# A change to a kernel

A Trainium2 kernel in raw Bass. Each change is traced through the code before it is run; then its result is given, and at the end why.

## The inputs

From the reference program:

~~~python
D_MODEL = 1024
BATCH = 1
SEQ = 512
DEPTH = 1
DEC_BATCH = 1
DEC_SEQ = 1024
PAST_LEN = 128
A_WIDTH = D_MODEL
A_GROUPS = 8
A_GROUP_CH = A_WIDTH // A_GROUPS
CHUNK = 128
HEAD_DIM = 128
N_Q_HEADS = D_MODEL // HEAD_DIM
N_KV_HEADS = 2
WINDOW = 128
BLOCK = 128
ROPE_THETA = 10000.0
Q_W = N_Q_HEADS * HEAD_DIM
KV_W = N_KV_HEADS * HEAD_DIM
IN_W = 2 * A_WIDTH + Q_W + 2 * KV_W + 2 * D_MODEL
SPLITS = (A_WIDTH, 2 * A_WIDTH, 2 * A_WIDTH + Q_W, 2 * A_WIDTH + Q_W + KV_W,
          2 * A_WIDTH + Q_W + 2 * KV_W, 2 * A_WIDTH + Q_W + 2 * KV_W + D_MODEL)
N_GROUPS = 4
EXPERTS_PER_GROUP = 8
N_EXPERTS = N_GROUPS * EXPERTS_PER_GROUP
TOP_K = 2
D_EXPERT = 512
MOE_BLOCK = 128
EPS = 1e-6
NEG = -1e30
kernel_name = "hybrid_sgmlp_swa_hmoe_encoder"
_drawn_inputs = setup_inputs
def setup_inputs(seed: int = 0) -> dict:
    key = jax.random.key(seed)
    ks = jax.random.split(key, 24)
    f32 = jnp.float32
    L = DEPTH
    def nrm(k, shape, scale):
        return jax.random.normal(k, shape, f32) * scale
    def gain(k, shape):
        return 1.0 + 0.01 * jax.random.normal(k, shape, f32)
    return {
        "x_prompt": nrm(ks[0], (BATCH, SEQ, D_MODEL), 1.0),
        "x_sample": nrm(ks[1], (DEC_BATCH, DEC_SEQ, D_MODEL), 1.0),
        "norm_mix_g": gain(ks[2], (L, D_MODEL)),
        "w_in": nrm(ks[3], (L, D_MODEL, IN_W), D_MODEL ** -0.5),
        "norm_v_g": gain(ks[4], (L, A_WIDTH)),
        "w_spatial": nrm(ks[5], (L, A_GROUPS, CHUNK, CHUNK), CHUNK ** -0.5),
        "b_spatial": 1.0 + nrm(ks[6], (L, A_GROUPS, CHUNK), 0.02),
        "q_norm_g": gain(ks[7], (L, HEAD_DIM)),
        "k_norm_g": gain(ks[8], (L, HEAD_DIM)),
        "sink": nrm(ks[9], (L, N_Q_HEADS), 0.5),
        "w_proj_a": nrm(ks[10], (L, A_WIDTH, D_MODEL), A_WIDTH ** -0.5),
        "w_proj_b": nrm(ks[11], (L, Q_W, D_MODEL), Q_W ** -0.5),
        "w_out": nrm(ks[12], (L, D_MODEL, D_MODEL), D_MODEL ** -0.5),
        "norm_ffn_g": gain(ks[13], (L, D_MODEL)),
        "w_router_group": nrm(ks[14], (L, D_MODEL, N_GROUPS), D_MODEL ** -0.5),
        "b_router_group": nrm(ks[15], (L, N_GROUPS), 0.01),
        "w_router_expert": nrm(ks[16], (L, D_MODEL, N_EXPERTS), D_MODEL ** -0.5),
        "b_router_expert": nrm(ks[17], (L, N_EXPERTS), 0.01),
        "w_gate_e": nrm(ks[18], (L, N_EXPERTS, D_MODEL, D_EXPERT), D_MODEL ** -0.5),
        "w_up_e": nrm(ks[19], (L, N_EXPERTS, D_MODEL, D_EXPERT), D_MODEL ** -0.5),
        "w_down_e": nrm(ks[20], (L, N_EXPERTS, D_EXPERT, D_MODEL), D_EXPERT ** -0.5),
    }
def setup_inputs(seed=0):
    import zlib
    import numpy as np
    out = dict(_drawn_inputs(seed))
    spreads = {}
    factors = {'norm_mix_g': 2.896,
     'norm_v_g': 4.546,
     'b_spatial': 3.83,
     'q_norm_g': 8.0,
     'k_norm_g': 8.0,
     'sink': 8.0,
     'norm_ffn_g': 2.959,
     'b_router_group': 26.302,
     'b_router_expert': 3.642}
    for name, (base, spread) in spreads.items():
        noise = np.random.default_rng([zlib.crc32(name.encode()), seed]).standard_normal(out[name].shape)
        drawn = base * np.exp(spread * noise) if base else spread * noise
        out[name] = __import__('jax').numpy.asarray(drawn.astype(out[name].dtype))
    for name, factor in factors.items():
        out[name] = (out[name] * factor).astype(out[name].dtype)
    return out
~~~

## The kernel

This version passes the check below. Parts that the changes do not touch are left out, as marked.

~~~python
from contextlib import ExitStack
import numpy as np
import concourse.bass as bass
from concourse import mybir
F32 = mybir.dt.float32
F32R = mybir.dt.float32r
I32 = mybir.dt.int32
ALU = mybir.AluOpType
ACT = mybir.ActivationFunctionType
AX_X = mybir.AxisListType.X
P = 128
D = 1024
KT = D // P
HD = 128
NH, NKV = 8, 2
REP = NH // NKV
S_PROMPT, S_SAMPLE = 512, 1024
T = S_PROMPT + S_SAMPLE
G = 512
NG = T // G
GT = G // P
NT = T // P
N_GROUPS, EPG = 4, 8
NE = N_GROUPS * EPG
DE = 512
CAP = T
MAXB = 2 * T // P + NE
NTAB = MAXB + 8
EPS = 1e-6
NEG = -1e30
BIG = 3e38
U0, V0, Q0, K0, VA0, GA0, GB0 = 0, 1024, 2048, 3072, 3328, 3584, 4608
PANELS = [("w_in", K0, 256), ("w_in", VA0, 256), ("w_in", Q0, 512), ("w_in", Q0 + 512, 512),
# ... lines 34 to 37 left out
PK, PVA, PQ, PGB, PPB, PV, PU, PGA, PPA, POUT = 0, 1, 2, 4, 6, 8, 10, 12, 14, 16
NP = len(PANELS)
NQ = 4
QPG = NP * NQ
NRAW = 3
NU = NH * GT
SCALE = float(HD) ** -0.5
def mixers(nc, a):
    with ExitStack() as ctx:
        base = nc.sbuf_base + (-nc.sbuf_base) % 64
        arena = {"at": base}
        def place(name, shape, dt, at=None):
            size = int(np.prod(shape[1:])) * 4
            if at is None:
                at = arena["at"]
                arena["at"] += size + (-size) % 32
            return nc.alloc_sbuf_tensor_at(name, shape, dt, offset=at)[...], at
# ... lines 55 to 109 left out
        main = [ctx.enter_context(nc.psum_tensor(f"main{i}", [P, 512], F32)) for i in range(4)]
        aux = [ctx.enter_context(nc.psum_tensor(f"aux{i}", [P, 512], F32)) for i in range(4)]
        def sem(name):
            return ctx.enter_context(nc.semaphore(name))
# ... lines 114 to 131 left out
        x2_done, y_out = sem("x2_done"), sem("y_out")
        pool_step, dve_step, settled = sem("pool_step"), sem("dve_step"), sem("settled")
        def quarter(i):
            p, q = divmod(i % QPG, NQ)
            name, c, n = PANELS[p]
            src = a[name][256 * q:256 * q + 256, c:c + n].rearrange("(k p) c -> p k c", p=P)
            buf = raw[i % NRAW][:, 0:2 * n].rearrange("p (k c) -> p k c", k=2)
            return src, buf, w_hi[p % 2][:, 2 * q:2 * q + 2, 0:n], w_lo[p % 2][:, 2 * q:2 * q + 2, 0:n]
        with nc.Block() as block:
            @block.sync
            def _(sp):
                sp.dma_start(ident, a["ident"]).then_inc(const_in, 16)
                sp.dma_start(g_mix, a["norm_mix_g"]).then_inc(const_in, 16)
                for i in range(NRAW):
                    src, buf, _, _ = quarter(i)
                    sp.dma_start(buf, src).then_inc(raw_in[i], 16)
                sp.dma_start(g_v, a["norm_v_g"]).then_inc(const_in, 16)
                for dst, name, n in ((gq, "q_norm_g", HD), (gk, "k_norm_g", HD), (sink, "sink", NH)):
                    sp.dma_start(dst, a[name].to_broadcast([P, n])).then_inc(const_in, 16)
                with sp.Fori(0, NG) as g:
                    for i in range(QPG):
                        sp.wait_ge(w_split, g * QPG + (i + 1))
                        src, buf, _, _ = quarter(i + NRAW)
                        sp.dma_start(buf, src).then_inc(raw_in[(i + NRAW) % NRAW], 16)
                sp.wait_ge(w_split, NG * QPG + 1)
                src, buf, _, _ = quarter(NRAW)
                sp.dma_start(buf, src).then_inc(raw_in[0], 16)
            @block.tensor
            def _(pe):
# ... lines 161 to 167 left out
                def take(b, g, reader, per, n):
                    if last[b] is not None:
                        sem_, per_, n_ = last[b]
                        pe.wait_ge(sem_, g * per_ + n_)
                    last[b] = (reader, per, n)
                    return aux[b]
                def transpose_h(g, k, ahead):
                    bank = take(k % 4, g, hT_done, KT, ahead * KT + k + 1)
                    for t in range(GT):
                        mm = pe.transpose(bank[:, t * P:(t + 1) * P], xn[:, t, k * P:(k + 1) * P], ident)
                    mm.then_inc(hT_ps, 1)
                def transpose_halo(g, ahead):
                    for b in range(2):
                        bank = take(b, g, hx_done, 2, 2 * ahead + b + 1)
                        for k in range(4):
                            c = (4 * b + k) * P
                            mm = pe.transpose(bank[:, k * P:(k + 1) * P], xh[:, c:c + P], ident)
                        mm.then_inc(hx_ps, 1)
# ... lines 186 to 197 left out
                def token_major(bank, stat_hi, stat_lo, p, side=None):
                    n = PANELS[p][2]
                    hi, lo = w_hi[p % 2], w_lo[p % 2]
                    for k in range(KT):
                        pe.matmul(bank[:, 0:n], stat_hi(k), hi[:, k, 0:n], start=(k == 0), stop=False)
                        pe.matmul(bank[:, 0:n], stat_hi(k), lo[:, k, 0:n], start=False, stop=False)
                        mm = pe.matmul(bank[:, 0:n], stat_lo(k), hi[:, k, 0:n], start=False, stop=(k == KT - 1))
                    return mm
# ... lines 206 to 214 left out
                def kT_tile(g, t):
                    pe.wait_ge(head_roped, g * 13 + (t + 1))
                    bank = take(2 + t % 2, g, kT_done, 5, t + 1)
                    for h in range(NKV):
                        mm = pe.transpose(bank[:, h * P:(h + 1) * P], kn[:, t, h * P:(h + 1) * P], ident)
                    mm.then_inc(kT_ps, 1)
                def qT_tile(g, i):
                    pe.wait_ge(head_roped, g * 13 + (5 + i + 1))
                    bank = take(2 + i % 2, g, qT_done, 8, i + 1)
                    for h in range(4):
                        mm = pe.transpose(bank[:, h * P:(h + 1) * P], qn[:, i // GT, i % GT, h * P:(h + 1) * P], ident)
                    mm.then_inc(qT_ps, 1)
# ... lines 227 to 254 left out
                def spatial(g, c):
                    bank = take(c % 4, g, mixed_ready, KT, c + 1)
                    for n in range(GT):
                        mm = pe.matmul(bank[:, n * P:(n + 1) * P], vn[:, n, c * P:(c + 1) * P], wsT[:, c, :],
                                       start=True, stop=True)
                    mm.then_inc(sp_ps, 1)
                first = list(last)
                with pe.Fori(0, NG) as g:
                    for p in range(NP):
# ... lines 264 to 297 left out
                                def side(i, p=p, j=j):
                                    attend(g, 16 * (p - PGB) + 4 * j + i)
# ... lines 300 to 315 left out
                        if p in (PK, PVA):
                            if p == PK:
                                pe.wait_ge(hx_done, g * 2 + 2)
                            bank = take(p, g, *((head_normed, 13, 5) if p == PK else (va_done, 5, 5)))
                            token_major(bank, lambda k: hx_hi[:, k, :], lambda k: hx_lo[:, k, :], p).then_inc(halo_ready, 1)
                        if p == PVA:
                            kT_tile(g, 4)
# ... lines 323 to 385 left out
                def copy_kT(g, t):
                    act.wait_ge(kT_ps, g * 5 + (t + 1))
                    b = 2 + t % 2
                    act.activation(kT[:, :, (t + 1) * P:(t + 2) * P], aux[b][:, 0:2 * P].rearrange("p (h q) -> p h q", h=2),
                                   ACT.Copy).then_inc(kT_done, 1)
                def copy_qT(g, i):
                    act.wait_ge(qT_ps, g * 8 + (i + 1))
                    b, q, t = 2 + i % 2, i // GT, i % GT
                    act.activation(qT[:, 4 * q:4 * q + 4, t * P:(t + 1) * P], aux[b][:].rearrange("p (h q) -> p h q", h=4),
                                   ACT.Copy).then_inc(qT_done, 1)
                def round_a(g, c):
                    act.wait_ge(a_ready, g * KT + (c + 1))
                    act.activation(aT_hi[:, c, :], tmp[c % 2], ACT.Copy).then_inc(a_hi_done, 1)
                def round_m(g, c):
                    act.wait_ge(m_ready, g * KT + (c + 1))
                    act.activation(m_hi[:, c, :], tmp[c % 2], ACT.Copy).then_inc(m_hi_done, 1)
# ... lines 402 to 472 left out
            def _(dve):
                def split_lo(g, i):
                    _, buf, hi, lo = quarter(i)
                    dve.wait_ge(w_hi_done, g * QPG + (i + 1))
                    dve.tensor_tensor(lo, buf, hi.bitcast(F32), ALU.subtract).then_inc(w_split, 1)
                def prep(n, k):
                    if k < 0:
                        dve.wait_ge(rsx_ready, n + 1)
                        for t in range(GT):
                            dve.tensor_scalar(xn[:, t, :], xn[:, t, :], rsx[:, t:t + 1], None, ALU.mult).then_inc(xn_ready, 1)
                        dve.tensor_scalar(xh, xh, rsx[:, 4:5], None, ALU.mult).then_inc(xn_ready, 1)
                    elif k < KT:
                        dve.wait_ge(hT_hi_done, n * KT + (k + 1))
# ... lines 486 to 503 left out
                for k in range(-1, KT + 2):
                    prep(0, k)
                def head_norm(g, i, bank, n, dst):
                    h = n // HD
                    dve.wait_ge(sq_ready, g * 13 + (i + 1))
                    dve.reduce_sum(ssq[:, 0:h], sq[:, 0:n].rearrange("p (h d) -> p h d", h=h), AX_X).then_inc(ssq_ready, 1)
                    dve.wait_ge(rsq_ready, g * 13 + (i + 1))
                    dve.tensor_tensor(dst, bank[:, 0:n].rearrange("p (h d) -> p h d", h=h),
                                      rsq[:, 0:h].unsqueeze(2).to_broadcast([P, h, HD]), ALU.mult).then_inc(head_normed, 1)
# ... lines 513 to 552 left out
                def a_lo(g, c):
                    dve.wait_ge(a_hi_done, g * KT + (c + 1))
                    dve.tensor_tensor(aT_lo[:, c, :], tmp[c % 2], aT_hi[:, c, :].bitcast(F32),
                                      ALU.subtract).then_inc(a_done, 1)
                with dve.Fori(0, NG) as g:
                    for p in range(NP):
# ... lines 559 to 561 left out
                        if p == PU:
                            dve.wait_ge(rsv_ready, g + 1)
                            for t in range(GT):
                                dve.tensor_scalar(vn[:, t, :], vn[:, t, :], rsv[:, t:t + 1], None, ALU.mult).then_inc(vn_ready, 1)
                        for j in range(4):
                            split_lo(g, NQ * (p + 1) + j)
# ... lines 568 to 615 left out
            def _(pool):
                def settle():
                    pool.sem_inc(settled, 1)
                def rms(out, ss, n, width, link):
                    settle()
                    pool.tensor_scalar(out, ss, 1.0 / width, EPS, ALU.mult, ALU.add).then_inc(pool_step, 1)
                    pool.wait_ge(pool_step, link())
                    return pool.tensor_tensor(out, out, half[:, 0:n], ALU.pow)
                counted = {"n": 0, "per": 0}
                def link_at(g, base):
                    def link():
                        counted["n"] += 1
                        return g * PER_BODY + (base + counted["n"])
                    return link
                PREP_STEPS = 1
                PER_BODY = 13 * 4 + 2 + 1
                def load_group(n, row, halo):
                    pool.dma_start(xn, a["x_all"][bass.ds(row, G), :].rearrange("(t p) d -> p t d", p=P)).then_inc(x_in, 16)
                    pool.dma_start(xh, a["x_all"][bass.ds(halo, P), :]).then_inc(xh_in, 16)
                    pool.dma_start(rope, a["rope"][bass.ds(n * P, P), :].rearrange("p (t c f) -> p t c f", t=5, c=2)).then_inc(table_in, 16)
                    pool.dma_start(mask, a["mask"][bass.ds(n * P, P), :].rearrange("p (m k) -> p m k", m=3)).then_inc(table_in, 16)
                pool.dma_start(ws, a["w_spatial"].rearrange("g p q -> p g q")).then_inc(ws_in, 16)
                pool.memset(half, -0.5).then_inc(const_set, 1)
# ... lines 639 to 644 left out
                with pool.Fori(0, NG) as g:
                    link = link_at(g, PREP_STEPS)
                    def rope_heads(i, t, n, gain, dst):
                        h = n // HD
                        pool.wait_ge(ssq_ready, g * 13 + (i + 1))
# ... lines 650 to 668 left out
                    def weigh(s):
                        if 0 <= s < NU:
                            pool.wait_ge(rden_ready, g * NU + (s + 1))
                            settle()
                            pool.tensor_scalar(pr[s % 3], pr[s % 3], stat[:, s % 4, 5:6], 1.0, ALU.mult,
                                               ALU.mult).then_inc(p_ready, 1)
# ... lines 675 to 712 left out
                    settle()
                    pool.dma_start(x2, a["x_all"][bass.ds(g * G, G), :].rearrange("(t p) d -> p t d", p=P)).then_inc(x2_in, 16)
                    load_group(g + 1, g * G + G, g * G + 2 * G)
                    pool.wait_ge(ssx_ready, g * 5 + 10)
                    rms(rsx[:, 0:5], ssx[:, 0:5], 5, D, link).then_inc(rsx_ready, 1)
                    for t in range(GT):
                        pool.wait_ge(x2_done, g * 8 + (8 + 4 + t + 1))
                        settle()
                        for dst in (a["y"], a["x2s"]):
                            pool.dma_start(dst[bass.ds(g * G + t * P, P), :], x2[:, t, :]).then_inc(y_out, 16)
                    pool.wait_ge(y_out, g * 2 * GT * 16 + 2 * GT * 16)
                assert counted["n"] == PER_BODY, counted
def route(nc, a):
    with ExitStack() as ctx:
        def sb(name, shape, dt=F32):
            return ctx.enter_context(nc.sbuf_tensor(name, shape, dt))[...]
        def sem(name):
            return ctx.enter_context(nc.semaphore(name))
# ... lines 731 to 752 left out
        A = [sb(f"r_A{k}", [P, NT, NE]) for k in range(2)]
# ... lines 754 to 761 left out
        bi = sb("r_bi", [1, NTAB])
        cmp_, cmpe = sb("r_cmp", [1, NTAB, NE]), sb("r_cmpe", [1, NTAB, NE])
        be, bs, bb = sb("r_be", [1, NTAB]), sb("r_bs", [1, NTAB]), sb("r_bb", [1, NTAB])
        tab = sb("r_tab", [1, 3, NTAB], I32)
        bank = [ctx.enter_context(nc.psum_tensor(f"r_ps{i}", [P, 512], F32)) for i in range(8)]
        const_in, x_in, zero_set, set_done, ids_done, pads_out, slots_set = (
            sem("r_const_in"), [sem(f"r_x_in{i}") for i in range(NG)], sem("r_zero_set"), sem("r_set_done"),
# ... lines 769 to 773 left out
        step, pstep, ent_ready, tab_ready, list_out, tab_out = (
            sem("r_step"), sem("r_pstep"), sem("r_ent_ready"), sem("r_tab_ready"), sem("r_list_out"), sem("r_tab_out"))
        with nc.Block() as block:
            @block.sync
            def _(sp):
                for dst, name in ((ident, "ident"), (g_ffn, "norm_ffn_g"), (upper, "upper")):
                    sp.dma_start(dst, a[name]).then_inc(const_in, 16)
                sp.dma_start(w_r[:, :, 0:N_GROUPS], a["w_router_group"].rearrange("(k p) c -> p k c", p=P)).then_inc(const_in, 16)
                sp.dma_start(w_r[:, :, N_GROUPS:], a["w_router_expert"].rearrange("(k p) c -> p k c", p=P)).then_inc(const_in, 16)
                sp.dma_start(bias[:, 0:N_GROUPS], a["b_router_group"].to_broadcast([P, N_GROUPS])).then_inc(const_in, 16)
                sp.dma_start(bias[:, N_GROUPS:], a["b_router_expert"].to_broadcast([P, NE])).then_inc(const_in, 16)
                sp.dma_start(cst, a["counts"].to_broadcast([P, 2 * (EPG + NE)]).rearrange("p (a b) -> p a b", a=2)).then_inc(const_in, 16)
                sp.dma_start(bi, a["blocks"]).then_inc(const_in, 16)
                for r in range(NG):
                    sp.dma_start(x[:, r * GT:(r + 1) * GT, :],
                                 a["x2s"][r * G:(r + 1) * G, :].rearrange("(t p) d -> p t d", p=P)).then_inc(x_in[r], 16)
                sp.wait_ge(zero_set, 1)
                for dst in (a["y"], a["x2s"]):
                    sp.dma_start(dst[T:T + P, :], zero).then_inc(pads_out, 16)
                sp.wait_ge(tab_ready, 1)
                sp.dma_start(a["table"], tab).then_inc(tab_out, 16)
                sp.wait_ge(tab_out, 16)
                sp.wait_ge(pads_out, 32)
            @block.tensor
            def _(pe):
                pe.wait_ge(const_in, 9 * 16)
                def transposes(r, k):
                    pe.wait_ge(x_in[r], 16)
                    n = r * KT + k
                    if n >= 4:
                        pe.wait_ge(t_done, n - 3)
                    for t in range(GT):
                        mm = pe.transpose(bank[n % 4][:, t * P:(t + 1) * P], x[:, r * GT + t, k * P:(k + 1) * P], ident)
                    mm.then_inc(t_ps, 1)
                def products(r):
                    pe.wait_ge(t_done, (r + 1) * KT)
                    for t in range(GT):
                        for k in range(KT):
                            mm = pe.matmul(bank[4 + r][:, 64 * t:64 * t + N_GROUPS + NE], h2T[:, r % 2, k, t * P:(t + 1) * P],
                                           w_r[:, k, :], start=(k == 0), stop=(k == KT - 1))
                    mm.then_inc(l_ps, 1)
                for r in range(NG):
                    for k in range(KT):
                        transposes(r, k)
                    products(r)
                pe.wait_ge(A_ready, 1)
                pe.wait_ge(set_done, 1)
                flat = Asum.rearrange("p t e -> p (t e)")
                pe.matmul(bank[0][:, 0:NT * NE], upper, flat, start=True, stop=True)
                pe.matmul(bank[1][:, 0:NT * NE], ones, flat, start=True, stop=True).then_inc(rank_ps, 1)
            @block.scalar
            def _(act):
                act.wait_ge(const_in, 9 * 16)
                for r in range(NG):
                    act.wait_ge(x_in[r], 16)
                    for k in range(KT):
                        n = r * KT + k
                        act.wait_ge(t_ps, n + 1)
                        if r == 2 and k == 0:
                            act.wait_ge(l_ps, 1)
                        act.activation(h2T[:, r % 2, k, :], bank[n % 4][:], ACT.Copy, scale=g_ffn[:, k:k + 1]).then_inc(t_done, 1)
                        if k % 2:
                            t = r * GT + k // 2
                            if t:
                                act.wait_ge(sq_done, t)
                            act.activation(junk, x[:, t, :], ACT.Square, accum_out=ss[:, t:t + 1]).then_inc(sq_done, 1)
                act.wait_ge(gsub_ready, 1)
                act.activation(eg, s4, ACT.Exp).then_inc(eg_done, 1)
                act.wait_ge(dif_ready, 1)
                act.activation(ratio, dif, ACT.Exp).then_inc(ratio_done, 1)
            @block.vector
            def _(dve):
                n = [0]
                def link(ins):
                    n[0] += 1
                    ins.then_inc(step, 1)
                    dve.wait_ge(step, n[0])
                def over(ap, n_):
                    return ap.unsqueeze(2).to_broadcast([P, NT, n_])
                def across(ap):
                    return ap.unsqueeze(1).to_broadcast([P, NT, ap.shape[-1]])
                dve.memset(zero, 0.0).then_inc(zero_set, 1)
# ... lines 856 to 868 left out
                def first_max(vals, width, top, scratch, onehot):
                    link(dve.tensor_reduce(top, vals, AX_X, ALU.max))
                    link(dve.tensor_tensor(scratch, vals, over(top, width), ALU.is_equal))
                    link(dve.scalar_tensor_tensor(out=scratch, in0=scratch, scalar=-100.0, in1=across(cst[:, 0, 0:width]),
                                                  op0=ALU.mult, op1=ALU.add))
                    link(dve.tensor_reduce(pick, scratch, AX_X, ALU.min))
                    link(dve.tensor_tensor(onehot, across(cst[:, 1, 0:width]), over(pick, width), ALU.is_equal))
# ... lines 876 to 919 left out
                link(dve.tensor_reduce(bs, cmpe, AX_X, ALU.max))
                link(dve.tensor_scalar(be, be, float(NE - 1), None, ALU.min))
                link(dve.tensor_tensor(bb, bi, bs, ALU.subtract))
                link(dve.tensor_scalar(bb, bb, float(P), None, ALU.mult))
                link(dve.scalar_tensor_tensor(out=bb, in0=be, scalar=float(CAP), in1=bb, op0=ALU.mult, op1=ALU.add))
                link(dve.tensor_scalar(bb, bb, float(NE * CAP - P), None, ALU.min))
                dve.tensor_copy(tab[:, 0, :], be)
                dve.tensor_copy(tab[:, 1, :], bb)
                link(dve.tensor_copy(tab[:, 2, :], pend[:, NE - 1:NE].to_broadcast([1, NTAB])))
                dve.sem_inc(tab_ready, 1)
            @block.gpsimd
            def _(pool):
                pool.memset(half, -0.5)
                pool.iota(pad[:, :, 0].bitcast(I32), pattern=[[0, CAP * NE // P // P], [1, P]], base=T, channel_multiplier=0)
                pool.memset(pad[:, :, 1], 0.0)
                pool.iota(ids, pattern=[[P, NT]], base=0, channel_multiplier=1).then_inc(ids_done, 1)
                pool.wait_ge(ids_done, 1)
                pool.dma_start(a["slots"].rearrange("(p c) two -> p c two", p=P), pad).then_inc(slots_set, 16)
                pool.wait_ge(sq_done, NT)
                pool.tensor_scalar(rs, ss, 1.0 / D, EPS, ALU.mult, ALU.add).then_inc(pstep, 1)
                pool.wait_ge(pstep, 1)
                pool.tensor_tensor(rs, rs, half, ALU.pow).then_inc(rs_done, 1)
                pool.wait_ge(ent_ready, 1)
                pool.wait_ge(slots_set, 16)
                for k in range(2):
                    for t in range(NT):
                        pool.indirect_dma_start(a["slots"], bass.IndirectOffsetOnAxis(ap=dest[:, k, t:t + 1], axis=0),
                                                ent[:, k, t, :], None).then_inc(list_out, 16)
                pool.wait_ge(list_out, 2 * NT * 16)
def experts(nc, a):
    with ExitStack() as ctx:
        def sb(name, shape, dt=F32):
            return ctx.enter_context(nc.sbuf_tensor(name, shape, dt))[...]
        def sem(name):
            return ctx.enter_context(nc.semaphore(name))
        wg, wu, wd = sb("e_wg", [P, KT, DE]), sb("e_wu", [P, KT, DE]), sb("e_wd", [P, DE // P, D])
        tab = sb("e_tab", [1, 3, NTAB], I32)
        ident, g_ffn, half = sb("e_ident", [P, P]), sb("e_g", [P, KT]), sb("e_half", [P, 1])
        nxt, cur, prv = sb("e_nxt", [P, 2]), sb("e_cur", [P, 2]), sb("e_prv", [P, 2])
        xg, junk = sb("e_xg", [P, D]), sb("e_junk", [P, D])
        ss, ms, rs, hrs, hrs2 = (sb(f"e_{n}", [P, 1]) for n in ("ss", "ms", "rs", "hrs", "hrs2"))
        xT = sb("e_xT", [P, KT, P])
        th, hid, hidT = sb("e_th", [P, DE]), sb("e_hid", [P, DE]), sb("e_hidT", [P, DE // P, P])
        yo = sb("e_yo", [P, D])
        ps_g, ps_u, ps_h = (ctx.enter_context(nc.psum_tensor(f"e_ps{n}", [P, 512], F32)) for n in "guh")
        ps_x = [ctx.enter_context(nc.psum_tensor(f"e_psx{i}", [P, 512], F32)) for i in range(2)]
        ps_y = [ctx.enter_context(nc.psum_tensor(f"e_psy{i}", [P, 512], F32)) for i in range(2)]
        tab_in, const_in, set_done = sem("e_tab_in"), sem("e_const_in"), sem("e_set_done")
        wg_in, wu_in, wd_in = sem("e_wg_in"), sem("e_wu_in"), sem("e_wd_in")
        slots_in, x_in, y_out = sem("e_slots_in"), sem("e_x_in"), sem("e_y_out")
        g_ps, u_ps, x_ps, y_ps, h_ps = sem("e_g_ps"), sem("e_u_ps"), sem("e_x_ps"), sem("e_y_ps"), sem("e_h_ps")
        xT_done, tanh_done, glu_done, hid_done, hidT_done, yo_done = (
            sem("e_xT_done"), sem("e_tanh_done"), sem("e_glu_done"), sem("e_hid_done"), sem("e_hidT_done"), sem("e_yo_done"))
        ss_done, rs_done, shifted, pstep, settled = (
            sem("e_ss_done"), sem("e_rs_done"), sem("e_shifted"), sem("e_pstep"), sem("e_settled"))
        with nc.Block() as block:
            def blocks(eng):
                eng.wait_ge(tab_in, 16)
                return eng.value_load(tab[0:1, 2, 0:1], min_val=2 * T // P, max_val=MAXB)
            @block.sync
            def _(sp):
                sp.dma_start(tab, a["table"]).then_inc(tab_in, 16)
                sp.dma_start(ident, a["ident"]).then_inc(const_in, 16)
                sp.dma_start(g_ffn, a["norm_ffn_g"]).then_inc(const_in, 16)
                n = blocks(sp)
                def expert(i):
                    return sp.value_load(tab[0:1, 0, bass.ds(i, 1)], min_val=0, max_val=NE - 1)
                def load_gate(e):
                    sp.dma_start(wg, a["w_gate_e"][bass.ds(e, 1), :, :].rearrange("o (k p) c -> p (o k) c", p=P)).then_inc(wg_in, 16)
                def load_up(e):
                    sp.dma_start(wu, a["w_up_e"][bass.ds(e, 1), :, :].rearrange("o (k p) c -> p (o k) c", p=P)).then_inc(wu_in, 16)
                def load_down(e):
                    sp.dma_start(wd, a["w_down_e"][bass.ds(e, 1), :, :].rearrange("o (k p) c -> p (o k) c", p=P)).then_inc(wd_in, 16)
                e = expert(0)
                load_gate(e)
                load_up(e)
                load_down(e)
                with sp.Fori(1, n) as i:
                    e = expert(i)
                    sp.wait_ge(g_ps, i)
                    sp.sem_inc(settled, 1)
                    load_gate(e)
                    sp.wait_ge(u_ps, i)
                    sp.sem_inc(settled, 1)
                    load_up(e)
                    sp.wait_ge(y_ps, i)
                    sp.sem_inc(settled, 1)
                    load_down(e)
            @block.tensor
            def _(pe):
                n = blocks(pe)
                pe.wait_ge(const_in, 32)
                def turn_x(i):
                    pe.wait_ge(x_in, (i + 1) * 16)
                    for b in range(2):
                        for k in range(4):
                            c = (4 * b + k) * P
                            mm = pe.transpose(ps_x[b][:, k * P:(k + 1) * P], xg[:, c:c + P], ident)
                        mm.then_inc(x_ps, 1)
                def gate_up(i):
                    pe.wait_ge(xT_done, i * 2 + 2)
                    for w, ps, w_in, done in ((wg, ps_g, wg_in, g_ps), (wu, ps_u, wu_in, u_ps)):
                        pe.wait_ge(w_in, (i + 1) * 16)
                        for k in range(KT):
                            mm = pe.matmul(ps[:], xT[:, k, :], w[:, k, :], start=(k == 0), stop=(k == KT - 1))
                        mm.then_inc(done, 1)
                def down(i):
                    pe.wait_ge(wd_in, (i + 1) * 16)
                    pe.wait_ge(hidT_done, i + 1)
                    for h in range(2):
                        for k in range(DE // P):
                            mm = pe.matmul(ps_y[h][:], hidT[:, k, :], wd[:, k, h * 512:(h + 1) * 512], start=(k == 0),
                                           stop=(k == DE // P - 1))
                    mm.then_inc(y_ps, 1)
                def turn_hidden(i):
                    pe.wait_ge(hid_done, i + 1)
                    for k in range(DE // P):
                        mm = pe.transpose(ps_h[:, k * P:(k + 1) * P], hid[:, k * P:(k + 1) * P], ident)
                    mm.then_inc(h_ps, 1)
                turn_x(0)
                gate_up(0)
                turn_x(1)
                turn_hidden(0)
                with pe.Fori(1, n) as i:
                    gate_up(i)
                    turn_x(i + 1)
                    pe.wait_ge(yo_done, i * 2)
                    down(i - 1)
                    turn_hidden(i)
                pe.wait_ge(yo_done, n * 2)
                down(n - 1)
            @block.scalar
            def _(act):
                n = blocks(act)
                def squares(i):
                    act.wait_ge(x_in, (i + 1) * 16)
                    act.activation(junk, xg, ACT.Square, accum_out=ss).then_inc(ss_done, 1)
                def tanh(i):
                    act.wait_ge(g_ps, i + 1)
                    act.wait_ge(rs_done, i + 1)
                    act.activation(th, ps_g[:], ACT.Tanh, scale=hrs).then_inc(tanh_done, 1)
                def hidden(i):
                    act.wait_ge(h_ps, i + 1)
                    act.activation(hidT, ps_h[:].rearrange("p (k q) -> p k q", k=DE // P), ACT.Copy).then_inc(hidT_done, 1)
                squares(0)
                tanh(0)
                act.wait_ge(ss_done, 1)
                squares(1)
                hidden(0)
                with act.Fori(1, n) as i:
                    tanh(i)
                    act.wait_ge(ss_done, i + 1)
                    squares(i + 1)
                    act.wait_ge(y_ps, i)
                    hidden(i)
            @block.vector
            def _(dve):
                n = blocks(dve)
                dve.wait_ge(const_in, 32)
                dve.sem_inc(yo_done, 2)
                def copy_x(i):
                    for b in range(2):
                        dve.wait_ge(x_ps, i * 2 + (b + 1))
                        dve.tensor_tensor(xT[:, 4 * b:4 * b + 4, :], ps_x[b][:].rearrange("p (k q) -> p k q", k=4),
                                          g_ffn[:, 4 * b:4 * b + 4].unsqueeze(2).to_broadcast([P, 4, P]),
                                          ALU.mult).then_inc(xT_done, 1)
                def glu(i):
                    dve.wait_ge(tanh_done, i + 1)
                    dve.scalar_tensor_tensor(out=th, in0=th, scalar=1.0, in1=ps_g[:], op0=ALU.add, op1=ALU.mult).then_inc(glu_done, 1)
                    dve.wait_ge(glu_done, i + 1)
                    dve.wait_ge(u_ps, i + 1)
                    dve.scalar_tensor_tensor(out=hid, in0=th, scalar=hrs2, in1=ps_u[:], op0=ALU.mult, op1=ALU.mult).then_inc(hid_done, 1)
                def weigh(i):
                    dve.wait_ge(y_ps, i + 1)
                    dve.wait_ge(shifted, i + 1)
                    for h in range(2):
                        dve.tensor_scalar(yo[:, h * 512:(h + 1) * 512], ps_y[h][:], prv[:, 1:2], None, ALU.mult).then_inc(yo_done, 1)
                copy_x(0)
                glu(0)
                copy_x(1)
                with dve.Fori(1, n) as i:
                    glu(i)
                    copy_x(i + 1)
                    weigh(i - 1)
                weigh(n - 1)
            @block.gpsimd
            def _(pool):
                pool.memset(half, -0.5).then_inc(set_done, 1)
                n = blocks(pool)
                pool.wait_ge(set_done, 1)
                def fetch(i):
                    first = pool.value_load(tab[0:1, 1, bass.ds(i, 1)], min_val=0, max_val=NE * CAP - P)
                    pool.dma_start(nxt, a["slots"][bass.ds(first, P), :]).then_inc(slots_in, 16)
                    pool.wait_ge(slots_in, (i + 1) * 16)
                    pool.sem_inc(settled, 1)
                    pool.indirect_dma_start(xg, None, a["x2s"], bass.IndirectOffsetOnAxis(ap=nxt[:, 0:1].bitcast(I32), axis=0)).then_inc(x_in, 16)
                def root(i, link):
                    pool.wait_ge(ss_done, i + 1)
                    pool.sem_inc(settled, 1)
                    pool.tensor_scalar(ms, ss, 1.0 / D, EPS, ALU.mult, ALU.add).then_inc(pstep, 1)
                    pool.wait_ge(pstep, link(1))
                    pool.tensor_tensor(rs, ms, half, ALU.pow).then_inc(pstep, 1)
                    pool.wait_ge(pstep, link(2))
                    pool.sem_inc(settled, 1)
                    pool.tensor_scalar(hrs, rs, 0.5, 1.0, ALU.mult, ALU.mult).then_inc(pstep, 1)
                    pool.wait_ge(pstep, link(3))
                    pool.tensor_tensor(hrs2, hrs, rs, ALU.mult).then_inc(rs_done, 1)
                def scatter():
                    pool.indirect_dma_start(a["y"], bass.IndirectOffsetOnAxis(ap=prv[:, 0:1].bitcast(I32), axis=0), yo, None,
                                            compute_op=ALU.add).then_inc(y_out, 16)
                fetch(0)
                root(0, lambda k: k)
                pool.wait_ge(x_ps, 2)
                pool.wait_ge(x_in, 16)
                pool.tensor_copy(cur, nxt).then_inc(pstep, 1)
                pool.wait_ge(pstep, 4)
                fetch(1)
                pool.wait_ge(hid_done, 1)
                root(1, lambda k: 4 + k)
                with pool.Fori(1, n) as i:
                    pool.wait_ge(x_ps, i * 2 + 2)
                    pool.wait_ge(x_in, i * 16 + 16)
                    pool.sem_inc(settled, 1)
                    pool.tensor_copy(prv, cur).then_inc(shifted, 1)
                    pool.wait_ge(shifted, i)
                    pool.sem_inc(settled, 1)
                    pool.tensor_copy(cur, nxt).then_inc(pstep, 1)
                    pool.wait_ge(pstep, i * 4 + 4)
                    fetch(i + 1)
                    pool.wait_ge(hid_done, i + 1)
                    root(i + 1, lambda k: i * 4 + (4 + k))
                    pool.wait_ge(yo_done, i * 2 + 2)
                    pool.sem_inc(settled, 1)
                    scatter()
                    pool.wait_ge(y_out, i * 16)
                pool.sem_inc(settled, 1)
                pool.tensor_copy(prv, cur).then_inc(shifted, 1)
                pool.wait_ge(yo_done, n * 2 + 2)
                pool.sem_inc(settled, 1)
                scatter()
                pool.wait_ge(y_out, n * 16)
_WEIGHTS = ["norm_mix_g", "w_in", "norm_v_g", "w_spatial", "b_spatial", "q_norm_g", "k_norm_g", "sink", "w_proj_a",
            "w_proj_b", "w_out", "norm_ffn_g", "w_router_group", "b_router_group", "w_router_expert",
            "b_router_expert", "w_gate_e", "w_up_e", "w_down_e"]
# ... lines 1164 to 1186 left out
def kernel(x_prompt, x_sample, **weights):
# ... lines 1188 to 1201 left out
    for name in arrays:
        arrays[name] = np.ascontiguousarray(arrays[name])
        a[name] = nc.dram_tensor(name, arrays[name].shape, mybir.dt.from_np(arrays[name].dtype), kind="ExternalInput").ap()
    a["y"] = nc.dram_tensor("y", (T + P, D), F32, kind="ExternalOutput").ap()
    a["x2s"] = nc.dram_tensor("x2s", (T + P, D), F32, kind="Internal").ap()
    a["slots"] = nc.dram_tensor("slots", (NE * CAP, 2), F32, kind="Internal").ap()
    a["table"] = nc.dram_tensor("table", (1, 3, NTAB), I32, kind="Internal").ap()
    build(nc, a)
    y = run_bass_kernel_spmd(nc, [arrays], core_ids=[0]).results[0]["y"]
    return y[None, :S_PROMPT], y[None, S_PROMPT:T]
def build(nc, a):
    mixers(nc, a)
    route(nc, a)
    experts(nc, a)
~~~

## The check

Each version is built for the chip and then run in the instruction-level simulator with its race detector on. The run must end, and the outputs must be finite and agree with the reference within bounds. A version can fail by a data race, a semaphore race, a deadlock, NaN or inf, wrong values, a read of memory that it has not written, or a refusal by the build. The simulator fills memory that was never written with NaN and refuses most reads of bytes that still belong to an earlier tile. The race detector takes semaphore waits and drains, with what follows from them, as order. Queue order serves between TensorE's matmuls and transposes, except in the row-tile case below; on another engine it does not order a compute instruction's write after an earlier compute instruction's read, whatever the distance. It also counts as data races, when nothing orders them, two engines on one PSUM bank and 32-partition quadrant, reads included; two matmuls from different row tiles of one tiling mode into one bank and quadrant; and two Pool instructions in which different Q7 cores both read or both write the same 16 partitions, the cores being counted from each operand's start partition. A wait on an engine's compute instruction covers its earlier compute instructions. Most reads of SBUF or PSUM bytes last written under another tensor's name are refused, padding included.

## Change 1, to the kernel above

~~~diff
--- before.py
+++ after.py
@@ -762,7 +762,8 @@
         bi = sb("r_bi", [1, NTAB])
         cmp_, cmpe = sb("r_cmp", [1, NTAB, NE]), sb("r_cmpe", [1, NTAB, NE])
         be, bs, bb = sb("r_be", [1, NTAB]), sb("r_bs", [1, NTAB]), sb("r_bb", [1, NTAB])
-        tab = sb("r_tab", [1, 3, NTAB], I32)
+        new = sb("r_new", [1, NTAB])
+        tab = sb("r_tab", [1, 4, NTAB], I32)
         bank = [ctx.enter_context(nc.psum_tensor(f"r_ps{i}", [P, 512], F32)) for i in range(8)]
         const_in, x_in, zero_set, set_done, ids_done, pads_out, slots_set = (
             sem("r_const_in"), [sem(f"r_x_in{i}") for i in range(NG)], sem("r_zero_set"), sem("r_set_done"),
@@ -920,11 +921,13 @@
                 link(dve.tensor_reduce(bs, cmpe, AX_X, ALU.max))
                 link(dve.tensor_scalar(be, be, float(NE - 1), None, ALU.min))
                 link(dve.tensor_tensor(bb, bi, bs, ALU.subtract))
+                link(dve.tensor_tensor(new, bi, bs, ALU.is_equal))
                 link(dve.tensor_scalar(bb, bb, float(P), None, ALU.mult))
                 link(dve.scalar_tensor_tensor(out=bb, in0=be, scalar=float(CAP), in1=bb, op0=ALU.mult, op1=ALU.add))
                 link(dve.tensor_scalar(bb, bb, float(NE * CAP - P), None, ALU.min))
                 dve.tensor_copy(tab[:, 0, :], be)
                 dve.tensor_copy(tab[:, 1, :], bb)
+                dve.tensor_copy(tab[:, 3, :], new)
                 link(dve.tensor_copy(tab[:, 2, :], pend[:, NE - 1:NE].to_broadcast([1, NTAB])))
                 dve.sem_inc(tab_ready, 1)
             @block.gpsimd
@@ -953,9 +956,10 @@
         def sem(name):
             return ctx.enter_context(nc.semaphore(name))
         wg, wu, wd = sb("e_wg", [P, KT, DE]), sb("e_wu", [P, KT, DE]), sb("e_wd", [P, DE // P, D])
-        tab = sb("e_tab", [1, 3, NTAB], I32)
+        tab = sb("e_tab", [1, 4, NTAB], I32)
         ident, g_ffn, half = sb("e_ident", [P, P]), sb("e_g", [P, KT]), sb("e_half", [P, 1])
-        nxt, cur, prv = sb("e_nxt", [P, 2]), sb("e_cur", [P, 2]), sb("e_prv", [P, 2])
+        ring = sb("e_ring", [P, 4, 2])
+        nxt, prv = sb("e_nxt", [P, 2]), sb("e_prv", [P, 2])
         xg, junk = sb("e_xg", [P, D]), sb("e_junk", [P, D])
         ss, ms, rs, hrs, hrs2 = (sb(f"e_{n}", [P, 1]) for n in ("ss", "ms", "rs", "hrs", "hrs2"))
         xT = sb("e_xT", [P, KT, P])
@@ -965,7 +969,7 @@
         ps_x = [ctx.enter_context(nc.psum_tensor(f"e_psx{i}", [P, 512], F32)) for i in range(2)]
         ps_y = [ctx.enter_context(nc.psum_tensor(f"e_psy{i}", [P, 512], F32)) for i in range(2)]
         tab_in, const_in, set_done = sem("e_tab_in"), sem("e_const_in"), sem("e_set_done")
-        wg_in, wu_in, wd_in = sem("e_wg_in"), sem("e_wu_in"), sem("e_wd_in")
+        wg_in, wu_in, wd_in = ([sem(f"e_{n}_in{h}") for h in range(2)] for n in ("wg", "wu", "wd"))
         slots_in, x_in, y_out = sem("e_slots_in"), sem("e_x_in"), sem("e_y_out")
         g_ps, u_ps, x_ps, y_ps, h_ps = sem("e_g_ps"), sem("e_u_ps"), sem("e_x_ps"), sem("e_y_ps"), sem("e_h_ps")
         xT_done, tanh_done, glu_done, hid_done, hidT_done, yo_done = (
@@ -978,33 +982,34 @@
                 return eng.value_load(tab[0:1, 2, 0:1], min_val=2 * T // P, max_val=MAXB)
             @block.sync
             def _(sp):
+                reads = {"w_gate_e": g_ps, "w_up_e": u_ps, "w_down_e": y_ps}
                 sp.dma_start(tab, a["table"]).then_inc(tab_in, 16)
                 sp.dma_start(ident, a["ident"]).then_inc(const_in, 16)
                 sp.dma_start(g_ffn, a["norm_ffn_g"]).then_inc(const_in, 16)
                 n = blocks(sp)
-                def expert(i):
-                    return sp.value_load(tab[0:1, 0, bass.ds(i, 1)], min_val=0, max_val=NE - 1)
-                def load_gate(e):
-                    sp.dma_start(wg, a["w_gate_e"][bass.ds(e, 1), :, :].rearrange("o (k p) c -> p (o k) c", p=P)).then_inc(wg_in, 16)
-                def load_up(e):
-                    sp.dma_start(wu, a["w_up_e"][bass.ds(e, 1), :, :].rearrange("o (k p) c -> p (o k) c", p=P)).then_inc(wu_in, 16)
-                def load_down(e):
-                    sp.dma_start(wd, a["w_down_e"][bass.ds(e, 1), :, :].rearrange("o (k p) c -> p (o k) c", p=P)).then_inc(wd_in, 16)
-                e = expert(0)
-                load_gate(e)
-                load_up(e)
-                load_down(e)
-                with sp.Fori(1, n) as i:
-                    e = expert(i)
-                    sp.wait_ge(g_ps, i)
-                    sp.sem_inc(settled, 1)
-                    load_gate(e)
-                    sp.wait_ge(u_ps, i)
-                    sp.sem_inc(settled, 1)
-                    load_up(e)
-                    sp.wait_ge(y_ps, i)
-                    sp.sem_inc(settled, 1)
-                    load_down(e)
+                def load(i, dst, name, w_in):
+                    e = sp.value_load(tab[0:1, 0, bass.ds(i, 1)], min_val=0, max_val=NE - 1)
+                    new = sp.value_load(tab[0:1, 3, bass.ds(i, 1)], min_val=0, max_val=1)
+                    k = dst.shape[1] // 2
+                    for h in range(2):
+                        if not isinstance(i, int):
+                            sp.wait_ge(reads[name], i * 2 + (h + (3 if name == "w_down_e" else -1)))
+                            sp.sem_inc(settled, 1)
+                        elif i:
+                            sp.wait_ge(reads[name], i * 2 + h - 1)
+                        src = a[name][bass.ds(e, 1), h * k * P:(h + 1) * k * P, :].rearrange("o (k p) c -> p (o k) c", p=P)
+                        sp.dma_start(dst[:, h * k:(h + 1) * k, :], src, cond=None if isinstance(i, int) and not i else new,
+                                     bounds_check=None).then_inc(w_in[h], 16)
+                load(0, wg, "w_gate_e", wg_in)
+                load(0, wu, "w_up_e", wu_in)
+                load(0, wd, "w_down_e", wd_in)
+                load(1, wg, "w_gate_e", wg_in)
+                load(1, wu, "w_up_e", wu_in)
+                with sp.Fori(1, n - 1) as i:
+                    load(i + 1, wg, "w_gate_e", wg_in)
+                    load(i + 1, wu, "w_up_e", wu_in)
+                    load(i, wd, "w_down_e", wd_in)
+                load(n - 1, wd, "w_down_e", wd_in)
             @block.tensor
             def _(pe):
                 n = blocks(pe)
@@ -1019,23 +1024,28 @@
                 def gate_up(i):
                     pe.wait_ge(xT_done, i * 2 + 2)
                     for w, ps, w_in, done in ((wg, ps_g, wg_in, g_ps), (wu, ps_u, wu_in, u_ps)):
-                        pe.wait_ge(w_in, (i + 1) * 16)
                         for k in range(KT):
+                            if k % 4 == 0:
+                                pe.wait_ge(w_in[k // 4], (i + 1) * 16)
                             mm = pe.matmul(ps[:], xT[:, k, :], w[:, k, :], start=(k == 0), stop=(k == KT - 1))
-                        mm.then_inc(done, 1)
+                            if k % 4 == 3:
+                                mm.then_inc(done, 1)
                 def down(i):
-                    pe.wait_ge(wd_in, (i + 1) * 16)
                     pe.wait_ge(hidT_done, i + 1)
-                    for h in range(2):
-                        for k in range(DE // P):
+                    for k in range(DE // P):
+                        if k % 2 == 0:
+                            pe.wait_ge(wd_in[k // 2], (i + 1) * 16)
+                        for h in range(2):
                             mm = pe.matmul(ps_y[h][:], hidT[:, k, :], wd[:, k, h * 512:(h + 1) * 512], start=(k == 0),
                                            stop=(k == DE // P - 1))
-                    mm.then_inc(y_ps, 1)
+                        if k % 2:
+                            mm.then_inc(y_ps, 1)
                 def turn_hidden(i):
                     pe.wait_ge(hid_done, i + 1)
                     for k in range(DE // P):
                         mm = pe.transpose(ps_h[:, k * P:(k + 1) * P], hid[:, k * P:(k + 1) * P], ident)
                     mm.then_inc(h_ps, 1)
+                pe.sem_inc(y_ps, 4)
                 turn_x(0)
                 gate_up(0)
                 turn_x(1)
@@ -1055,7 +1065,7 @@
                     act.wait_ge(x_in, (i + 1) * 16)
                     act.activation(junk, xg, ACT.Square, accum_out=ss).then_inc(ss_done, 1)
                 def tanh(i):
-                    act.wait_ge(g_ps, i + 1)
+                    act.wait_ge(g_ps, i * 2 + 2)
                     act.wait_ge(rs_done, i + 1)
                     act.activation(th, ps_g[:], ACT.Tanh, scale=hrs).then_inc(tanh_done, 1)
                 def hidden(i):
@@ -1070,7 +1080,7 @@
                     tanh(i)
                     act.wait_ge(ss_done, i + 1)
                     squares(i + 1)
-                    act.wait_ge(y_ps, i)
+                    act.wait_ge(y_ps, i * 2 + 4)
                     hidden(i)
             @block.vector
             def _(dve):
@@ -1087,10 +1097,10 @@
                     dve.wait_ge(tanh_done, i + 1)
                     dve.scalar_tensor_tensor(out=th, in0=th, scalar=1.0, in1=ps_g[:], op0=ALU.add, op1=ALU.mult).then_inc(glu_done, 1)
                     dve.wait_ge(glu_done, i + 1)
-                    dve.wait_ge(u_ps, i + 1)
+                    dve.wait_ge(u_ps, i * 2 + 2)
                     dve.scalar_tensor_tensor(out=hid, in0=th, scalar=hrs2, in1=ps_u[:], op0=ALU.mult, op1=ALU.mult).then_inc(hid_done, 1)
                 def weigh(i):
-                    dve.wait_ge(y_ps, i + 1)
+                    dve.wait_ge(y_ps, i * 2 + 6)
                     dve.wait_ge(shifted, i + 1)
                     for h in range(2):
                         dve.tensor_scalar(yo[:, h * 512:(h + 1) * 512], ps_y[h][:], prv[:, 1:2], None, ALU.mult).then_inc(yo_done, 1)
@@ -1107,10 +1117,17 @@
                 pool.memset(half, -0.5).then_inc(set_done, 1)
                 n = blocks(pool)
                 pool.wait_ge(set_done, 1)
-                def fetch(i):
+                def load_slots(i):
                     first = pool.value_load(tab[0:1, 1, bass.ds(i, 1)], min_val=0, max_val=NE * CAP - P)
-                    pool.dma_start(nxt, a["slots"][bass.ds(first, P), :]).then_inc(slots_in, 16)
-                    pool.wait_ge(slots_in, (i + 1) * 16)
+                    pool.dma_start(ring[:, i % 4, :] if isinstance(i, int) else ring[:, bass.ds(i % 4, 1), :],
+                                   a["slots"][bass.ds(first, P), :]).then_inc(slots_in, 16)
+                def entry(i):
+                    return ring[:, i % 4, :] if isinstance(i, int) else ring[:, bass.ds(i % 4, 1), :].rearrange("p o c -> p (o c)")
+                def gather(i, copied):
+                    pool.wait_ge(slots_in, i * 16 + 16)
+                    pool.sem_inc(settled, 1)
+                    pool.tensor_copy(nxt, entry(i)).then_inc(pstep, 1)
+                    pool.wait_ge(pstep, copied)
                     pool.sem_inc(settled, 1)
                     pool.indirect_dma_start(xg, None, a["x2s"], bass.IndirectOffsetOnAxis(ap=nxt[:, 0:1].bitcast(I32), axis=0)).then_inc(x_in, 16)
                 def root(i, link):
@@ -1127,37 +1144,42 @@
                 def scatter():
                     pool.indirect_dma_start(a["y"], bass.IndirectOffsetOnAxis(ap=prv[:, 0:1].bitcast(I32), axis=0), yo, None,
                                             compute_op=ALU.add).then_inc(y_out, 16)
-                fetch(0)
-                root(0, lambda k: k)
+                load_slots(0)
+                pool.iota(prv[:, 0:1].bitcast(I32), pattern=[[0, 1]], base=T, channel_multiplier=1)
+                pool.memset(yo, 0.0).then_inc(pstep, 1)
+                pool.wait_ge(pstep, 1)
+                scatter()
+                gather(0, 2)
+                load_slots(1)
+                root(0, lambda k: 2 + k)
                 pool.wait_ge(x_ps, 2)
                 pool.wait_ge(x_in, 16)
-                pool.tensor_copy(cur, nxt).then_inc(pstep, 1)
-                pool.wait_ge(pstep, 4)
-                fetch(1)
+                gather(1, 6)
+                load_slots(2)
                 pool.wait_ge(hid_done, 1)
-                root(1, lambda k: 4 + k)
+                root(1, lambda k: 6 + k)
                 with pool.Fori(1, n) as i:
                     pool.wait_ge(x_ps, i * 2 + 2)
                     pool.wait_ge(x_in, i * 16 + 16)
+                    gather(i + 1, i * 4 + 6)
+                    load_slots(i + 2)
+                    pool.wait_ge(y_out, i * 16)
                     pool.sem_inc(settled, 1)
-                    pool.tensor_copy(prv, cur).then_inc(shifted, 1)
+                    pool.tensor_copy(prv, entry(i + 3)).then_inc(shifted, 1)
+                    pool.wait_ge(hid_done, i + 1)
+                    root(i + 1, lambda k: i * 4 + (6 + k))
                     pool.wait_ge(shifted, i)
-                    pool.sem_inc(settled, 1)
-                    pool.tensor_copy(cur, nxt).then_inc(pstep, 1)
-                    pool.wait_ge(pstep, i * 4 + 4)
-                    fetch(i + 1)
-                    pool.wait_ge(hid_done, i + 1)
-                    root(i + 1, lambda k: i * 4 + (4 + k))
                     pool.wait_ge(yo_done, i * 2 + 2)
                     pool.sem_inc(settled, 1)
                     scatter()
-                    pool.wait_ge(y_out, i * 16)
+                pool.wait_ge(y_out, n * 16)
                 pool.sem_inc(settled, 1)
-                pool.tensor_copy(prv, cur).then_inc(shifted, 1)
+                pool.tensor_copy(prv, entry(n + 3)).then_inc(shifted, 1)
+                pool.wait_ge(shifted, n)
                 pool.wait_ge(yo_done, n * 2 + 2)
                 pool.sem_inc(settled, 1)
                 scatter()
-                pool.wait_ge(y_out, n * 16)
+                pool.wait_ge(y_out, n * 16 + 16)
 _WEIGHTS = ["norm_mix_g", "w_in", "norm_v_g", "w_spatial", "b_spatial", "q_norm_g", "k_norm_g", "sink", "w_proj_a",
             "w_proj_b", "w_out", "norm_ffn_g", "w_router_group", "b_router_group", "w_router_expert",
             "b_router_expert", "w_gate_e", "w_up_e", "w_down_e"]
@@ -1205,7 +1227,7 @@
     a["y"] = nc.dram_tensor("y", (T + P, D), F32, kind="ExternalOutput").ap()
     a["x2s"] = nc.dram_tensor("x2s", (T + P, D), F32, kind="Internal").ap()
     a["slots"] = nc.dram_tensor("slots", (NE * CAP, 2), F32, kind="Internal").ap()
-    a["table"] = nc.dram_tensor("table", (1, 3, NTAB), I32, kind="Internal").ap()
+    a["table"] = nc.dram_tensor("table", (1, 4, NTAB), I32, kind="Internal").ap()
     build(nc, a)
     y = run_bass_kernel_spmd(nc, [arrays], core_ids=[0]).results[0]["y"]
     return y[None, :S_PROMPT], y[None, S_PROMPT:T]
~~~

### Trace

1. The diff in order.
   - Route: adds `new` [1, 64] and a fourth row in `tab`; adds one `is_equal` and one copy on DVE.
   - Experts: `tab` grows; `cur` gives way to `ring` [128, 4, 2]; the weight semaphores become pairs.
   - SP: loads by halves with `cond=new`, gate and up one block ahead.
   - PE: waits and increments per half; `down` has k outside h; `sem_inc(y_ps, 4)`.
   - ACT and DVE: new wait values on `g_ps`, `u_ps`, `y_ps`.
   - Pool: `load_slots`, `entry`, `gather`, a zero scatter to pad rows, new `pstep` and `y_out` counts.
   - DRAM: `table` becomes (1, 4, 64).

2. Is the `new` row right and written? `new` compares `bi` with `bs`, and `bs` is complete after its linked wait. The following lines change `bb`, not `bi` or `bs`. `bb` is `be*CAP + (bi-bs)*P`, so `bs` must be the expert's first block; `new` is 1 exactly at each expert's first block, and an empty expert contributes no block. The copy to `tab[:, 3, :]` precedes the linked copy of row 2, whose wait covers earlier DVE instructions, and only then comes `sem_inc(tab_ready, 1)`. The lines that form the input of `bs`, `cmpe`, are left out. The float 1.0 becomes integer 1, inside the 0..1 range.

3. Gate and up loads. After block j-1 half h, `g_ps` is 2(j-1)+h+1 = 2j+h-1, which is the wait in `load(j, ...)`. For j=1 the waits are 1 and 2; for j=2 (loop trip 1) 3 and 4; for the last, j=n-1, 2n-3 and 2n-2. The halves are k 0..3 and 4..7, rows 0..511 and 512..1023, and the PE increments at k=3 and k=7. A half being overwritten while the PE reads the other half touches disjoint bytes.

4. Down loads. `y_ps` starts at 4. After down(j-1) half h it is 4+2(j-1)+h+1 = 2j+h+3, the wait in `load(j, wd)`. For j=1 that is 5 and 6. In `down`, k=1 and k=3 increment on the h=1 matmul, issued after every read of the half; the Trainium skill's TensorE page says matmuls complete in program order. `ps_y[0]` and `ps_y[1]` are separate banks, so interleaving their groups does not clear each other's bits: the PSUM page confines the clearing to one bank.

5. Can two weight DMAs share a count? Load j half h waits for the PE's read of half h of block j-1, and the PE had waited for `w_in[h]` at 16j. So each semaphore has one DMA in flight. A skipped load leaves the same expert's weights in place. Whether a DMA with a false `cond` still increments is something that the printed lines do not settle; every consumer counts on it.

6. Does SP's new order lock against PE? Trip i loads gate/up(i+1), needing gate_up(i), then down(i), needing down(i-1). PE trip i needs gate/up(i), loaded in SP trip i-1 or the prologue, and wd(i-1), loaded in SP trip i-1. The latter follows gate/up(i), which needs only gate_up(i-1). At the end SP's trip n-2 loads gate/up(n-1), and `load(n - 1, wd)` serves PE's closing down(n-1). No cycle is formed.

7. Readers on ACT and DVE. Complete gate(i) and up(i) give 2i+2, as waited. `hidden(i)` overwrites `hidT` after `y_ps` 2i+4, down(i-1) complete. `weigh(i)` waits for 2i+6, down(i) complete. PE's wait for `yo_done` at 2i before down(i-1) means weigh(i-2) is complete, since the counter starts at 2.

8. Pool `pstep` by hand. Memset 1; gather(0) copy 2; root(0) 3, 4, 5; gather(1) 6; root(1) 7, 8, 9. Trip 1: gather(2) 10, root(2) 11 to 13. Trip 2: gather(3) 14. The formulas 4i+6 and 4i+6+k give these numbers, so counts and waits match.

9. Ring reuse. Trip i writes slot (i+2)%4, last holding block i-2. Its last read is the `prv` copy of trip i-1, closed there by `wait_ge(shifted, i)` with that trip's i. Trip 1 writes slot 3, unused; trip 2 writes slot 0, read in trip 1 and waited at `shifted` 1. `entry(i + 3)` is slot (i-1)%4, whose load was waited long before. The final `entry(n + 3)` is block n-1, while the outstanding load(n+1) fills a slot two away. Each gather waits for all issued slot loads before the next is issued, so only one is in flight. The largest table index is n+1, at most 57 of 64.
   Is an unread final load harmful? It reads `slots`, fully initialised in route, and its offset is clamped. Nothing later uses its bytes.

10. `nxt` and `xg`. Trip i waits `x_in` 16i+16, so gather(i) has finished with `nxt`. `x_ps` 2i+2 covers PE's read of `xg`, and root(i) waited for squares(i). The copy carries float words with int bits on Pool, as the earlier `cur` and `prv` copies did with the ids used for scattering; the added copy is of the same kind.

11. The zero scatter. `iota` writes `prv` column 0 with T+p and `memset` writes `yo`; `wait_ge(pstep, 1)` on the later instruction covers both. Rows 1536..1663 exist in `y` and were zeroed under `pads_out`. Can DVE write `yo` during this DMA? weigh(0) waits for `shifted` 1, which follows `wait_ge(y_out, 16)`. Column 1 of `prv` is unread until the first copy fills it.

12. `prv` and `y_out` later. Before trip i's copy, `y_out` 16i covers the dummy and scatters 0..i-2, and trip i-1's wait for `yo_done` 2i covers weigh(i-2). Scatter of block i-1 waits for `shifted` i and `yo_done` 2i+2. After the loop the copy waits 16n; the finish waits 16n+16, matching n+1 scatters. Accumulates into `y` thus never overlap, as the DMA page demands.

13. Legality. `ring[:, bass.ds(...), :]` as DMA destination is [128, 1, 2] against [128, 2]: 256 elements each, partitions in dim 0. The compute operand is merged to two dims. Whether the builder takes the extra unit dim and the `% 4` expression is not shown. SBUF growth is a few hundred bytes.

14. Weighing. No count or lifetime was found broken. The riskiest new access is the ring slot rewritten by `load_slots(i + 2)`, closed by the previous trip's `pool.wait_ge(shifted, i)`; the overlapped weight halves are closed by the 2j+h-1 and 2j+h+3 waits. Remaining doubt lies with conditional DMA, and with dynamic slicing in the builder. The forecast is a pass.

Verdict before the run: it passes the check (chance of passing: 80 in 100).

### Result

The version passed the check.

## Why change 1 passed

A near version deadlocked:

~~~text
DeadlockException: Deadlock detected!
simulate(): machine quiescent with 24 timeline(s) still parked — deadlock:
  core 0 I-7132: parked on SemWait { wait: SyncWait { sync_type: semaphore, id: 215, ant_name: Some("e_y_ps"), wait_mode: sem_ge_reg, wait_value: None, wait_reg: Some("SP_tmp_7129") }, receive_overhead_ns: 0 }
  core 0 I-7322: parked on SemWait { wait: SyncWait { sync_type: semaphore, id: 210, ant_name: Some("e_x_in"), wait_mode: sem_ge_reg, wait_value: None, wait_reg: Some("PE_tmp_7319") }, receive_overhead_ns: 29 }
[cut]
~~~

From that version to this one:

~~~diff
--- before.py
+++ after.py
@@ -994,5 +994,5 @@
                     for h in range(2):
                         if not isinstance(i, int):
-                            sp.wait_ge(reads[name], i * 2 + (h + (1 if name == "w_down_e" else -1)))
+                            sp.wait_ge(reads[name], i * 2 + (h + (3 if name == "w_down_e" else -1)))
                             sp.sem_inc(settled, 1)
                         elif i:
@@ -1046,5 +1046,5 @@
                         mm = pe.transpose(ps_h[:, k * P:(k + 1) * P], hid[:, k * P:(k + 1) * P], ident)
                     mm.then_inc(h_ps, 1)
-                pe.sem_inc(y_ps, 2)
+                pe.sem_inc(y_ps, 4)
                 turn_x(0)
                 gate_up(0)
@@ -1081,5 +1081,5 @@
                     act.wait_ge(ss_done, i + 1)
                     squares(i + 1)
-                    act.wait_ge(y_ps, i * 2 + 2)
+                    act.wait_ge(y_ps, i * 2 + 4)
                     hidden(i)
             @block.vector
@@ -1101,5 +1101,5 @@
                     dve.scalar_tensor_tensor(out=hid, in0=th, scalar=hrs2, in1=ps_u[:], op0=ALU.mult, op1=ALU.mult).then_inc(hid_done, 1)
                 def weigh(i):
-                    dve.wait_ge(y_ps, i * 2 + 4)
+                    dve.wait_ge(y_ps, i * 2 + 6)
                     dve.wait_ge(shifted, i + 1)
                     for h in range(2):
@@ -1162,5 +1162,5 @@
                     pool.wait_ge(x_ps, i * 2 + 2)
                     pool.wait_ge(x_in, i * 16 + 16)
-                    gather(i + 1, i * 5 + 5)
+                    gather(i + 1, i * 4 + 6)
                     load_slots(i + 2)
                     pool.wait_ge(y_out, i * 16)
@@ -1168,5 +1168,5 @@
                     pool.tensor_copy(prv, entry(i + 3)).then_inc(shifted, 1)
                     pool.wait_ge(hid_done, i + 1)
-                    root(i + 1, lambda k: i * 5 + (5 + k))
+                    root(i + 1, lambda k: i * 4 + (6 + k))
                     pool.wait_ge(shifted, i)
                     pool.wait_ge(yo_done, i * 2 + 2)
~~~

The riskiest place is Pool's `pstep` schedule, because two gathers and two roots run before the loop and set the count from which it starts. One round adds 1 in `gather` and 3 in `root` (its fourth operation raises `rs_done`), so the stride is 4. Before the loop `pstep` is 9: memset 1, `gather(0)` 2, `root(0)` 5, `gather(1)` 6, `root(1)` 9. Trip 1 makes 10 and then 13; trip 2 makes 14. `gather(i + 1, i * 4 + 6)` asks for exactly 10 and 14.

The near version waited for `i * 5 + 5`. That is also 10 in trip 1, with root waits 11 to 13, so trip 1 ran. In trip 2 it asked for 15, while its own copy had brought the count only to 14. Pool stopped before the gather of block 3, so `x_in` stayed at 48 and PE's `turn_x(3)` parked on 64, matching the message's `e_x_in`. PE had not reached `down(1)`, so `y_ps` was 4 and SP's `load(2, wd)` parked on 5, matching `e_y_ps`. The message prints no wait values and cuts Pool's entry, so these trips are recounted from the code.

The `y_ps` edits shift the start and every wait by 2 together and change no order. The rule is from the code: an awaited count must be reachable by increments that do not depend on that wait.

The trace in hindsight. The forecast was right. Step 8 decided it: its numbers 1, 2, 5, 6, 9, 10, 13, 14 recount correctly, and 14 is the value the near version missed.

Step 6 is false in one case: "wd(i-1), loaded in SP trip i-1". For PE trip 1 it is `load(0, wd, ...)`, issued before SP's loop; the conclusion stands.

Step 5 left open whether a DMA with false `cond` still increments, and step 13 whether the builder takes the `% 4` slices. The pass settles the second for build and simulator. It settles the first there too if some expert had two blocks, which the printed lines do not show. The chip is not run. Step 2 rested partly on left-out lines forming `bs`.

To carry over. When steps that increment a shared counter are added to or removed from a software-pipelined loop, recount the increments per trip and test each wait formula on at least two trips, since a wrong stride can agree on the first.
